# A change to a kernel

A Trainium2 kernel in raw Bass for eight cores. Each change is traced through the code before it is run; then its result is given, and at the end why.

## The inputs

From the reference program:

~~~python
D_MODEL = 1024
BATCH = 1
SEQ = 2048
DEPTH = 1
N_MEM = 256
GLA_HEADS = 4
GLA_DK = D_MODEL // 16
GLA_DV = D_MODEL // 8
GLA_RANK = 16
GLA_GATE_NORM = 16.0
GLA_CHUNK = 64
SB_HEADS = 4
SB_DH = D_MODEL // 16
SB_BLOCK = 128
SB_GROUPS = 8
MEM_HEADS = 4
MEM_DH = D_MODEL // 16
GLA_QK_W = GLA_HEADS * GLA_DK
GLA_V_W = GLA_HEADS * GLA_DV
SB_W = SB_HEADS * SB_DH
MEM_W = MEM_HEADS * MEM_DH
D_MIX = GLA_V_W + SB_W + MEM_W
SPLIT_NAMES = ("gla_q", "gla_k", "gla_v", "gla_gate", "gla_alpha",
               "sb_q", "sb_k", "sb_v", "sb_gate", "mem_q", "mem_gate")
SPLIT_SIZES = (GLA_QK_W, GLA_QK_W, GLA_V_W, GLA_V_W, GLA_RANK,
               SB_W, SB_W, SB_W, SB_W, MEM_W, MEM_W)
D_IN = 3088
ALPHA = (2.0 * DEPTH) ** 0.25
BETA = (8.0 * DEPTH) ** -0.25
LN_EPS = 1e-5
RMS_EPS = 1e-6
kernel_name = "gla_stickbreaking_memxattn_deepnorm_hybrid"
_drawn_inputs = setup_inputs
def setup_inputs(seed: int = 0) -> dict:
    key = jax.random.key(seed)
    ks = jax.random.split(key, 10)
    x = jax.random.normal(ks[0], (BATCH, SEQ, D_MODEL), jnp.float32)
    mem = jax.random.normal(ks[1], (BATCH, N_MEM, D_MODEL), jnp.float32)
    col_scale = np.full((D_IN,), D_MODEL ** -0.5, np.float32)
    off = 0
    for name, n in zip(SPLIT_NAMES, SPLIT_SIZES):
        if name in ("gla_v", "sb_v"):
            col_scale[off:off + n] *= BETA
        off += n
    w_in = jax.random.normal(ks[2], (DEPTH, D_MODEL, D_IN), jnp.float32) * jnp.asarray(col_scale)
    w_alpha2 = jax.random.normal(ks[3], (DEPTH, GLA_RANK, GLA_QK_W), jnp.float32) * GLA_RANK ** -0.5
    b_alpha = 0.1 * jax.random.normal(ks[4], (DEPTH, GLA_QK_W), jnp.float32)
    gla_norm_w = 1.0 + 0.02 * jax.random.normal(ks[5], (DEPTH, GLA_DV), jnp.float32)
    mkv_scale = np.concatenate([np.full((MEM_W,), D_MODEL ** -0.5, np.float32),
                                np.full((MEM_W,), D_MODEL ** -0.5 * BETA, np.float32)])
    w_mem_kv = jax.random.normal(ks[6], (DEPTH, D_MODEL, 2 * MEM_W), jnp.float32) * jnp.asarray(mkv_scale)
    w_out = jax.random.normal(ks[7], (DEPTH, D_MIX, D_MODEL), jnp.float32) * (D_MIX ** -0.5 * BETA)
    ln_g = 1.0 + 0.02 * jax.random.normal(ks[8], (DEPTH, D_MODEL), jnp.float32)
    ln_b = 0.02 * jax.random.normal(ks[9], (DEPTH, D_MODEL), jnp.float32)
    return {"x": x, "mem": mem, "w_in": w_in, "w_alpha2": w_alpha2, "b_alpha": b_alpha,
            "gla_norm_w": gla_norm_w, "w_mem_kv": w_mem_kv, "w_out": w_out,
            "ln_g": ln_g, "ln_b": ln_b}
def setup_inputs(seed=0):
    import zlib
    import numpy as np
    out = dict(_drawn_inputs(seed))
    spreads = {}
    factors = {'mem': 6.657,
     'b_alpha': 6.255,
     'gla_norm_w': 43.02,
     'w_mem_kv': 5.744,
     'ln_g': 8.984,
     'ln_b': 8.555}
    for name, (base, spread) in spreads.items():
        noise = np.random.default_rng([zlib.crc32(name.encode()), seed]).standard_normal(out[name].shape)
        drawn = base * np.exp(spread * noise) if base else spread * noise
        out[name] = __import__('jax').numpy.asarray(drawn.astype(out[name].dtype))
    for name, factor in factors.items():
        out[name] = (out[name] * factor).astype(out[name].dtype)
    return out
~~~

## The kernel

This version passes the check below. Parts that the changes do not touch are left out, as marked.

~~~python
import concourse.bass as bass
from concourse import mybir
from concourse.alu_op_type import AluOpType as ALU
from contextlib import ExitStack
F32 = mybir.dt.float32
F32R = mybir.dt.float32r
I32 = mybir.dt.int32
AX = mybir.AxisListType
ACT = mybir.ActivationFunctionType
CORES = 8
P = 128
T = 2048
D = 1024
KC = D // P
OWN = T // CORES
TILES = OWN // P
NPAIR = T // OWN
NPRE = NPAIR - 1
BANK = 512
N_MEM = 256
GLA_H, DK, DV, RANK = 4, 64, 128, 16
# ... lines 22 to 24 left out
W = PAIRS * P
MB = N_MEM // P
HW = SB_H * DH
SCALE = DH ** -0.5
GATE_NORM = 16.0
ALPHA = 2.0 ** 0.25
LN_EPS, RMS_EPS = 1e-5, 1e-6
# ... lines 32 to 40 left out
XQ = 4
GATE_COLS = [GG, GG + 2 * P, SG, MG]
X_OWN = 2
HALF, LO_ROW, BIAS_ROW = P // 2, 2 * RANK, 3 * RANK
STACK = HALF + BIAS_ROW + 1
W_EARLY = (GLA_H, GLA_H + 1)
# ... lines 47 to 50 left out
def three_passes(hi, lo, x_hi, x_lo):
    return ((hi, x_hi), (hi, x_lo), (lo, x_hi))
def project_own(nc, ins, ident, later, x_hi, x_lo, x_raw, wk, wvka, q_both, gate, gv, qs, att, kd, end_decay, mem_out, o_sb, state, scratch, units_ps, k_ps, block, sems):
    UNITS = ["gk", "ga", "gq", "mq", "sq", "gv0", "km", "vm", "sv", "sk"]
    ITEMS = ["gk0", "gk1", "gk2", "gk3", "ga", "gq0", "gq1", "mq", "sq", "gv0", "mem", "km", "vm", "wvka0", "wvka1", "wk", "next"]
    PIECES = {"gk": XQ, "gq": 2}
    MEM = 0
# ... lines 58 to 68 left out
    NB = 2
    with ExitStack() as ctx:
        sb = lambda n, s, d=F32: ctx.enter_context(nc.sbuf_tensor(n, s, d))
# ... lines 72 to 95 left out
        bank = ctx.enter_context(nc.psum_tensor("own_bank", [P, 5, BANK], F32))
# ... lines 97 to 129 left out
        def places(name):
            at = place[name]
# ... lines 132 to 169 left out
        def head_rows(h):
            return slice(h % 2 * DK, h % 2 * DK + DK)
# ... lines 172 to 189 left out
        def _(pool):
            nc.gpsimd.memset(places("ga")[0][:, 0:KC * P].bitcast(F32), 0.0).then_inc(pads_set, 1)
            pool.wait_ge(pads_set, 1)
            for pad in mq_pad:
                for half in range(2):
                    rows = slice((1 - half) * DH, (2 - half) * DH)
# ... lines 196 to 218 left out
        def _(act):
            load_table(nc, EXP_LN_SET)
            def round_item(name):
# ... lines 222 to 234 left out
                nc.scalar.activation(hi, raw, ACT.Copy).then_inc(rounded, 1)
            def take(name):
                act.wait_ge(acc_ready, unit_at[name] + 1)
                acc = of_unit(name)
                if name in TAKEN_BY_ACT:
                    if name == "vm":
                        last = nc.scalar.activation(vm, acc, ACT.Copy)
                    elif name == "gv0":
                        last = nc.scalar.activation(gv[:, :, 0:2 * P], acc, ACT.Copy)
                    else:
                        for a in range(2):
                            last = nc.scalar.activation(qk[:, :, W + a * P:W + (a + 1) * P],
                                                        acc[:, a, :].rearrange("p (s t) -> p s t", t=P), ACT.Copy)
                    last.then_inc(evacuated_act, 1)
                    return
                if name == "km":
                    last = nc.scalar.activation(km[0], acc, ACT.Copy)
                else:
                    to = q_both if name == "sq" else mq_pad[0]
                    for half in range(2):
                        rows = slice(half * DH, (half + 1) * DH)
                        last = nc.scalar.activation(to[rows, half::2, :], acc[rows], ACT.Copy)
                last.then_inc(act_taken, 1)
            def softplus():
# ... lines 259 to 262 left out
                nc.scalar.activation(view, view, ACT.Exp, scale=-1.0).then_inc(soft_exp, 1)
                act.wait_ge(soft_exp, 1)
                nc.scalar.activation(view, view, ACT.Ln, bias=1.0).then_inc(log_done, 1)
            def take_g(s):
                act.wait_ge(summed, PAIRS * (s + 1))
                nc.scalar.activation(fac[:, s, FROM_START, :].rearrange("p (a t) -> p a t", t=P),
                                     gsum[:, :, s * P:(s + 1) * P], ACT.Copy, scale=1.0 / GATE_NORM).then_inc(g_copied, 1)
            def factors(s):
# ... lines 271 to 273 left out
                nc.scalar.activation(fac[:, s], fac[:, s], ACT.Exp, scale=-1.0).then_inc(fac_done, 1)
            def exps(s):
                act.wait_ge(top_done, s + 1)
                for h in range(MEM_H):
                    scores = wide_ps[:, h // 2, h % 2 * N_MEM:(h % 2 + 1) * N_MEM]
                    last = nc.scalar.activation(probs[:, s, h, :], scores, ACT.Exp, bias=top[:, s, h:h + 1], scale=SCALE,
                                                accum_out=total[:, s, h:h + 1])
                last.then_inc(exp_done, 1)
            def copy_probs(s):
# ... lines 283 to 285 left out
                nc.scalar.activation(probsT[:, :, :].rearrange("p (b j) t -> p b j t", b=2),
                                     wide_ps.rearrange("p b (j t) -> p b j t", t=P), ACT.Copy
                                     ).then_inc(pt_done, 1)
            def spread_queries(s, b):
# ... lines 290 to 294 left out
                for l, c in list(enumerate(LEVELS))[2 * b:2 * b + 2]:
                    for half in range(2):
                        rows = slice(half * DK, (half + 1) * DK)
                        last = nc.scalar.activation(
                            spread[rows, l, :, half, :].rearrange("p a (b r) -> p a b r", r=c),
                            fac[rows, s, l, :].rearrange("p (a b u r) -> p a b u r", a=PAIRS, u=2, r=c)[:, :, :, 1, :], ACT.Copy)
                last.then_inc(spread_done, 1)
            for q in range(XQ):
                act.wait_ge(x_loaded[q], 16)
                (hi,), raw = x_quarter(q, x_hi)
                nc.scalar.activation(hi, raw, ACT.Copy).then_inc(x_rounded, 1)
# ... lines 306 to 338 left out
            nc.scalar.activation(kd[:, :], kd_ps, ACT.Copy).then_inc(natural, 1)
# ... lines 340 to 347 left out
        def _(dve):
# ... lines 349 to 352 left out
            def take(name):
# ... lines 354 to 358 left out
                if name in ("sq", "mq"):
                    hi, lo = (q_both, q_both) if name == "sq" else mq_pad
                    for half in range(2):
                        rows = slice(half * DH, (half + 1) * DH)
                        to = slice((1 - half) * DH, (2 - half) * DH) if name == "sq" else rows
# ... lines 364 to 374 left out
            def maxima(s):
# ... lines 376 to 379 left out
                nc.vector.tensor_scalar(top[:, s, :], top[:, s, :], -SCALE, None, ALU.mult).then_inc(top_done, 1)
            def take_memory(s):
# ... lines 382 to 385 left out
                nc.vector.tensor_tensor(mem_out[:, s, :].rearrange("p (h d) -> p h d", d=DH),
                                        mo_ps[:, s, :].rearrange("p (h d) -> p h d", d=DH),
                                        inverse[:, s, :].rearrange("p (h a) -> p h a", a=1).to_broadcast([P, MEM_H, DH]),
                                        ALU.mult).then_inc(mo_read, 1)
# ... lines 390 to 392 left out
            def multiply(s):
                dve.wait_ge(fac_done, s + 1)
                dve.wait_ge(*taken("gq"))
                for l, c in enumerate(LEVELS):
                    view = blocks(fac[:, s, l, :], c)
                    nc.vector.tensor_tensor(view, roles(s, c), view, ALU.mult)
                if s == 0:
                    nc.vector.tensor_tensor(fac[:, s, TO_END, :], qk[:, s, 0:W], fac[:, s, TO_END, :], ALU.mult)
                    nc.vector.tensor_copy(end_decay[:, :], fac[:, s, FROM_START, :].rearrange(
                        "p (a t) -> p a t", t=P)[:, :, P - 1:P].rearrange("p a b -> p (a b)"))
                nc.vector.tensor_tensor(qs[:, s, :], qk[:, s, W:2 * W], fac[:, s, FROM_START, :], ALU.mult).then_inc(m_done, 1)
            def overlay(s, first, end):
# ... lines 405 to 407 left out
                for l in range(first, end):
# ... lines 409 to 411 left out
                    if l == NL:
                        ins_ = nc.vector.copy_predicated(
                            att[:, s], ident[:, :].bitcast(I32).rearrange("p (h t) -> p h t", h=1).to_broadcast([P, GLA_H, P]),
                            kq_ps[:, s * GLA_H:(s + 1) * GLA_H].rearrange("p (h a) -> p h a", a=1).to_broadcast([P, GLA_H, P]))
                    else:
                        c, shape = LEVELS[l], "p (h b r) -> p h b r"
                        ins_ = nc.vector.copy_predicated(
                            att[:, s].rearrange("p h (b u r) -> p h b u r", u=2, r=c)[:, :, :, 1, :],
                            level_mask[:, l, :].bitcast(I32).rearrange(shape, h=1, r=c).to_broadcast([P, GLA_H, P // (2 * c), c]),
                            lev_ps(l // 2)[:, (l % 2) * W:(l % 2 + 1) * W].rearrange(shape, h=GLA_H, r=c))
# ... lines 422 to 438 left out
            for a in range(PAIRS):
                last = nc.vector.tensor_scalar(logit[:, a, :], logit_ps[:, a * OWN:(a + 1) * OWN], b2[:, a:a + 1], None, ALU.add)
# ... lines 441 to 447 left out
            for s in range(TILES):
                for a in range(PAIRS):
                    cols = slice(s * P, (s + 1) * P)
                    nc.vector.tensor_tensor_scan(gsum[:, a, cols], unit[:, :], soft[:, a, cols], 0.0, ALU.mult, ALU.add
# ... lines 452 to 469 left out
            nc.vector.tensor_tensor(same_token, qk[:, :, 0:W], qk[:, :, W:2 * W], ALU.mult).then_inc(same_done, 1)
# ... lines 471 to 478 left out
        def _(pe):
            def run(name, *between):
# ... lines 481 to 490 left out
                acc, at = units_ps[u % NB], MEM if name in ("km", "vm") else X_OWN
# ... lines 492 to 495 left out
                if name == "ga":
                    w = whi[:, 0:KC * P].rearrange("p (k c) -> p k c", c=P)
                    for k in range(KC):
                        for x in (x_hi, x_lo):
                            last = nc.tensor.matmul(acc[:, 0:OWN], w[:, k, :], x[:, at, k, :],
                                                    start=(k == 0 and x is x_hi), stop=(k == KC - 1 and x is x_lo))
                elif name == "gk":
                    for q in range(XQ):
                        pe.wait_ge(x_split, q + 1)
                        pe.wait_ge(*split_done(f"gk{q}"))
                        for a, n in ((a, n) for a in range(2) for n in range(KC // XQ)):
                            k, at_ = q * KC // XQ + n, (q * 2 + a) * KC // XQ + n
                            ws = (w[:, at_ * P:(at_ + 1) * P] for w in (whi, wlo))
                            for i, (w, x) in enumerate(three_passes(*ws, x_hi[:, at, k], x_lo[:, at, k])):
                                last = nc.tensor.matmul(acc[:, a * OWN:(a + 1) * OWN], w, x, start=(k == 0 and a == 0 and i == 0),
                                                        stop=(k == KC - 1 and a == 1 and i == 2), skip_group_check=True)
                elif name in ("vm", "gv0", "sv"):
                    for i in range(2):
                        for k in range(KC):
# ... lines 515 to 519 left out
                            for n, (w, x) in enumerate(three_passes(*ws, x_hi[:, at, k], x_lo[:, at, k])):
                                last = nc.tensor.matmul(acc[:, i * 2 * P:(i + 1) * 2 * P], x[:, i * P:(i + 1) * P], w,
                                                        start=(k == 0 and n == 0), stop=(k == KC - 1 and n == 2))
                else:
                    for a in range(2):
                        if a and name == "gq":
                            pe.wait_ge(*split_done("gq1"))
                        for k in range(KC):
                            work_before(a, k)
                            ws = (w[:, (a * KC + k) * P:(a * KC + k + 1) * P] for w in (whi, wlo))
                            for n, (w, x) in enumerate(three_passes(*ws, x_hi[:, at, k], x_lo[:, at, k])):
# ... lines 531 to 540 left out
            def scores(s):
# ... lines 542 to 544 left out
                for h in range(MEM_H):
                    out_ = wide_ps[:, h // 2, h % 2 * N_MEM:(h % 2 + 1) * N_MEM]
                    q = [m[:, h, s * P:(s + 1) * P] for m in mq_pad]
                    for n, (a, b) in enumerate(three_passes(*q, km[0][:, h // 2, :], km[1][:, h // 2, :])):
# ... lines 549 to 566 left out
            def level_bank(s, b):
# ... lines 568 to 571 left out
                for l in range(2 * b, min(2 * b + 2, NL)):
                    for a in range(PAIRS):
                        at = (l % 2) * W + a * P
                        last = nc.tensor.matmul(lev_ps(b)[:, at:at + P], fac[:, s, l, a * P:(a + 1) * P],
                                                spread[:, l, a, :, :].rearrange("p h r -> p (h r)"), start=True, stop=True)
                last.then_inc(lev_ready, 1)
            def keys_queries():
                pe.wait_ge(same_done, 1)
                for s in range(TILES):
                    for a in range(PAIRS):
                        at = s * GLA_H + 2 * a
                        last = nc.tensor.matmul(kq_ps[:, at:at + 2], same_token[:, s, a * P:(a + 1) * P], of_half[:, :],
# ... lines 584 to 609 left out
def stick_prefix(nc, ins, x_hi, x_lo, x_raw, wk, wvka, q_both, v_ps, kt_ps, ident, k_all, ga_all, o_sb, gate, w2_raw, w2, low_0, low_t, k_ps, block, sems, own):
# ... lines 611 to 616 left out
    OUT_STEPS = slice(0, 2), slice(2, 4)
    GATE_STEPS = [(LAST - 1, 0), (LAST - 1, 2), (LAST, 0), (LAST, 1), (LAST, 2)]
    with ExitStack() as ctx:
        sb = lambda n, s, d=F32: ctx.enter_context(nc.sbuf_tensor(n, s, d))
# ... lines 621 to 653 left out
        HEAD_ROWS = [(slice(half * DH, (half + 1) * DH), slice(half, None, 2)) for half in range(2)]
        QUARTERS = SB_H
        def turned(n):
            return [(i, i * P) for i in range(2)] if n < SB_H else [(slice(0, 2), 0)]
# ... lines 658 to 666 left out
        def quarter(j, h):
            ks = slice(h * KC // QUARTERS, (h + 1) * KC // QUARTERS)
# ... lines 669 to 680 left out
        def low_columns(b):
            cols = slice((b - 1) * BANK, min(b * BANK, NPRE * OWN - BANK))
            return cols, k_ps[0:RANK, 0:cols.stop - cols.start]
# ... lines 684 to 713 left out
        def _(pool):
# ... lines 715 to 729 left out
            for b in range(1, KC // 2):
# ... lines 731 to 733 left out
                cols, _ = low_columns(b)
                nc.gpsimd.tensor_copy(low_t[HALF:HALF + RANK, cols], low_t[0:RANK, cols].bitcast(F32)).then_inc(low_copied, 1)
            pool.wait_ge(low_copied, KC // 2 - 1)
        @block.scalar
        def _(act):
            def round_x(j, h):
# ... lines 740 to 743 left out
                nc.scalar.activation(hi, raw, ACT.Copy).then_inc(x_rounded, 1)
            def sigmoids(n):
# ... lines 746 to 752 left out
                nc.scalar.activation(beta[:, s], z, ACT.Sigmoid, scale=SCALE)
                nc.scalar.activation(keep[:, s], z, ACT.Sigmoid, scale=-SCALE).then_inc(sig_done, 1)
            def round_keys(j):
# ... lines 756 to 760 left out
                for rows, heads in HEAD_ROWS:
                    last = nc.scalar.activation(k_both[rows, j % 2, heads, :], kt_ps[rows, :].rearrange("p (a t) -> p a t", a=2), ACT.Copy)
                last.then_inc(kt_rounded, 1)
            def round_values(j):
# ... lines 765 to 771 left out
                nc.scalar.activation(v_both[:, j % 2, :, :, 0, :], v_ps[:, :].rearrange("p (i h d) -> p i h d", i=2, d=DH),
                                     ACT.Copy).then_inc(v_rounded, 1)
            def take_gla(j, i):
                act.wait_ge(k_ready, 2 * (j - 1) + i + 1)
                nc.scalar.activation(k_all[:, j - 1, i, :], k_ps[:, 0:HW], ACT.Copy)
                nc.scalar.activation(ga_all[:, j - 1, i, :], k_ps[:, HW:HW + RANK], ACT.Copy).then_inc(k_taken, 1)
            def round_wT(n):
# ... lines 779 to 781 left out
                for i, first in turned(n):
                    last = nc.scalar.activation(wT_words(0, n)[:, i, first:], turned_words()[:, i, first:], ACT.Copy)
                last.then_inc(wt_rounded, 1)
            def round_gate_weights(g):
# ... lines 786 to 790 left out
                nc.scalar.activation(hi, raw, ACT.Copy).then_inc(gw_rounded, 1)
            def round_low(b):
                act.wait_ge(low_turned, b + 1)
                cols, turned = low_columns(b)
                nc.scalar.activation(low_t[0:RANK, cols], turned, ACT.Copy).then_inc(low_rounded, 1)
            def move_output(act, c):
                heads = OUT_STEPS[c]
                act.wait_ge(av_done, SB_H * LAST + heads.stop)
                nc.scalar.activation(o_sb[0:DH, heads, :], ob[DH:2 * DH, heads, :], ACT.Copy).then_inc(o_moved, 1)
# ... lines 800 to 808 left out
            for n in range(NUNIT):
# ... lines 810 to 820 left out
                if n == NUNIT - 1:
# ... lines 822 to 824 left out
                    for i in range(2):
                        last = nc.scalar.activation(hi[:, i], raw[:, i], ACT.Copy)
# ... lines 827 to 836 left out
                if n == SB_H:
                    act.wait_ge(w2_loaded, 16)
                    nc.scalar.activation(w2[:, :], w2_raw[:, :], ACT.Copy).then_inc(w2_rounded, 1)
                if (j, h) == (LAST, 1):
                    act.wait_ge(low_set, 2)
                    act.wait_ge(low_turned, 1)
                    for rows in (slice(0, RANK), slice(HALF, HALF + RANK)):
                        last = nc.scalar.activation(low_0[rows, :], k_ps[0:RANK, :], ACT.Copy)
# ... lines 845 to 856 left out
        def _(dve):
# ... lines 858 to 874 left out
            def weights(n):
# ... lines 876 to 889 left out
                for t in range(TILES):
                    k = keep[:, ring, t, 0:seen(j, t)][:, ::-1]
                    last = nc.vector.tensor_tensor_scan(prod[:, s, t, 0:seen(j, t)][:, ::-1], k, k,
                                                        1.0 if j == 0 else before[:, t, :], ALU.mult, ALU.bypass)
# ... lines 894 to 896 left out
                for tiles in ([slice(t, t + 1) for t in range(TILES)] if j == 0 else [slice(0, TILES)]):
                    keys = seen(j, tiles.start)
                    last = nc.vector.tensor_tensor(prod[:, s, tiles, 1:keys + 1], beta[:, ring, tiles, 0:keys],
                                                   prod[:, s, tiles, 1:keys + 1], ALU.mult)
# ... lines 901 to 907 left out
            def sum_output(dve, c):
                dve.wait_ge(o_moved, c + 1)
                for h in range(SB_H)[OUT_STEPS[c]]:
                    last = nc.vector.tensor_tensor(o_sb[HEAD_ROWS[h % 2][0], h // 2 * 2, :], ob[0:DH, h, :], o_sb[0:DH, h, :], ALU.add)
                last.then_inc(o_summed, 1)
            def split_low(b):
                dve.wait_ge(low_rounded, b + 1)
                cols, turned = low_columns(b)
                nc.vector.tensor_tensor(low_t[LO_ROW:LO_ROW + RANK, cols], turned, low_t[0:RANK, cols].bitcast(F32), ALU.subtract
                                        ).then_inc(low_done, 1)
            def take_gate(g):
                dve.wait_ge(gate_sig, g + 1)
                for a in range(2):
                    view = gate_view(g)[:, a]
                    last = nc.vector.tensor_tensor(view, view, gate_bank(g)[:, a], ALU.mult)
# ... lines 923 to 971 left out
        def _(pe):
            def products(j):
# ... lines 974 to 978 left out
                def keys(a):
                    ops = [(w[:, k, :], x[:, k, :]) for k in range(KC) for w, x in three_passes(wk[0][:, a], wk[1][:, a], *xs)]
                    group(kt_ps[:, a * OWN:(a + 1) * OWN], ops, (kt_taken, j) if a == 0 else None, kt_ready if a else None)
                def by_token(out, i, cols, wait, signal):
                    ops = [(x[:, k, i * P:(i + 1) * P], w[:, k, cols]) for k in range(KC) for w, x in three_passes(*wvka, *xs)]
                    group(out, ops, wait, signal)
                def gla(i):
                    by_token(k_ps[:, 0:HW + RANK], i, slice(HW, VKA),
                             (k_taken, 2 * (j - 1) + i) if j > 1 or i else (own["overlaid"], own["overlays"]), k_ready)
                def values(i):
                    by_token(v_ps[:, i * HW:(i + 1) * HW], i, slice(0, HW), (v_taken, j) if i == 0 else None,
# ... lines 990 to 999 left out
            def gate_products(g):
# ... lines 1001 to 1003 left out
                for a in range(2):
                    ops = [op for k in range(KC) for op in three_passes(whi[:, a, k], wlo[:, a, k], x_hi[:, X_OWN, k], x_lo[:, X_OWN, k])]
                    for n, (w, x) in enumerate(ops):
                        first, last = n == 0, n == len(ops) - 1
# ... lines 1008 to 1018 left out
            def scores(n):
# ... lines 1020 to 1027 left out
                for t in range(TILES):
                    out, queries = zs[:, n % 2, t * OWN:(t + 1) * OWN], slice(t * P, (t + 1) * P)
# ... lines 1030 to 1032 left out
            def turn(n):
# ... lines 1034 to 1036 left out
                for i in range(2):
                    for t in range(i if n < SB_H else 0, TILES):
                        at = (i * TILES + t) * P
                        last = nc.tensor.transpose(tb[:, at:at + P], prod[:, n % PROD, t, 1 + i * P:1 + (i + 1) * P], ident[:])
                last.then_inc(w_turned, 1)
            def weighted_sum(n):
# ... lines 1043 to 1046 left out
                for i in range(2):
                    first = i * P if n < SB_H else 0
                    for part in range(2):
                        last = nc.tensor.matmul(ob[:, h, first:], v_both[:, j % 2, i, h, :, :].rearrange("p b d -> p (b d)"),
# ... lines 1051 to 1053 left out
                                                skip_group_check=True)
# ... lines 1055 to 1113 left out
def gla_prefix(nc, ins, x_hi, x_lo, x_words, wk, k_all, ga_all, ident, later, w2, low_0, low_t, low_words, k_ps, gate, gv, mem_out, o_sb, w_raw, w_early, late, loads, block, sems, stick):
    with ExitStack() as ctx:
        sb = lambda n, s, d=F32: ctx.enter_context(nc.sbuf_tensor(n, s, d))
# ... lines 1117 to 1123 left out
        g_hi, g_lo = own_parts(x_hi), own_parts(x_lo)
# ... lines 1125 to 1186 left out
        def _(act):
            def softplus(p, step=None):
# ... lines 1189 to 1195 left out
                if step in (None, 1):
                    act.wait_ge(abs_done, p + 1)
                    nc.scalar.activation(view, view, ACT.Exp, scale=-1.0).then_inc(exp_done, 1)
                if step in (None, 2):
                    act.wait_ge(exp_done, p + 1)
                    nc.scalar.activation(view, view, ACT.Ln, bias=1.0).then_inc(ln_done, 1)
            def round_la(p):
# ... lines 1203 to 1205 left out
                nc.scalar.activation(la_parts[0][:, p % 2], la[:, p % 2], ACT.Copy).then_inc(la_rounded, 1)
            def decays(p, i):
# ... lines 1208 to 1210 left out
                nc.scalar.activation(dec[:, p % 2, i, :], cum[:, 0:W], ACT.Exp, scale=1.0 / GATE_NORM).then_inc(dec_done, 1)
            def round_kd(p, *tile):
# ... lines 1213 to 1215 left out
                nc.scalar.activation(kd_hi[:, p % 2, *tile], dec[:, p % 2, *tile], ACT.Copy).then_inc(kd_rounded, 1)
            def round_x(p, i):
# ... lines 1218 to 1221 left out
                nc.scalar.activation(x_hi[:, p % 2, i], x_raw[p % 2][:, i], ACT.Copy).then_inc(x_rounded, 1)
# ... lines 1223 to 1245 left out
            for p in range(1, NPRE):
# ... lines 1247 to 1257 left out
                if p == NPRE - 3:
                    act.wait_ge(ahead_gated, 2)
                    act.wait_ge(v1_ready, 1)
                    nc.scalar.activation(g_hi[:, :, GLA_H:KC], gate[:, :, GLA_H:KC], ACT.Copy).then_inc(ahead_rounded, 1)
            act.wait_ge(wv_loaded, 16)
            act.wait_ge(m_done, NPRE - 1)
            nc.scalar.activation(wv0[0], wv_raw, ACT.Copy).then_inc(w_rounded, 1)
            for b in range(KC // 2):
                act.wait_ge(m_done, NPRE + b)
                nc.scalar.activation(mt_hi[:, b], mt[:, 2 * b:2 * b + 2, :], ACT.Copy).then_inc(mt_rounded, 1)
            act.wait_ge(later_loaded, 16 * len(loads))
            act.wait_ge(cum_ready, 2 * NPRE)
            for n, k in enumerate(W_EARLY):
                nc.scalar.activation(w_early[0][:, n], w_raw[:, k], ACT.Copy).then_inc(w_rounded, 1)
        @block.vector
        def _(dve):
# ... lines 1274 to 1282 left out
            def decay_keys(p, *tile):
                dve.wait_ge(dec_done, 2 - tile[0] if tile else 2 * p + 2)
                nc.vector.tensor_tensor(dec[:, p % 2, *tile], dec[:, p % 2, *tile], k_all[:, p, *tile], ALU.mult).then_inc(kd_done, 1)
# ... lines 1286 to 1293 left out
            def gate_ahead(first, parts):
                dve.wait_ge(stick["gate_taken"], len(GATE_COLS))
                view = gate[:, :, first:first + 2, :]
                for s in range(TILES):
                    last = nc.vector.tensor_tensor(view[:, s], parts[:, s], view[:, s], ALU.mult)
                last.then_inc(ahead_gated, 1)
            nc.vector.tensor_scalar(up_to_r[:, :], later[:, :], -1.0, 1.0, ALU.mult, ALU.add).then_inc(rounded_set, 1)
# ... lines 1301 to 1312 left out
            gate_ahead(GLA_H + 2, mem_ps.rearrange("p (s c) t -> p s c t", s=TILES))
# ... lines 1314 to 1320 left out
            for p in range(1, NPRE):
# ... lines 1322 to 1333 left out
                if p == 3:
                    dve.wait_ge(stick["o_summed"], 2)
                    gate_ahead(GLA_H, o_sb[:, 0::2, :].rearrange("p c (s t) -> p s c t", t=P))
                if p == NPRE - 3:
                    dve.wait_ge(ahead_rounded, 1)
                    nc.vector.tensor_tensor(g_lo[:, :, GLA_H:KC], gate[:, :, GLA_H:KC], g_hi[:, :, GLA_H:KC].bitcast(F32),
# ... lines 1340 to 1352 left out
            for half in range(2):
                rows = slice(half * DK, (half + 1) * DK)
# ... lines 1355 to 1358 left out
        def _(pe):
            def logits(p):
# ... lines 1361 to 1369 left out
                for i in range(2):
                    at = (first + i) * P
                    last = nc.tensor.matmul(logit[p % 2][:, i * W:(i + 1) * W], low[:, at:at + P], w2[:, :],
                                            start=True, stop=True)
                last.then_inc(logit_ready, 1)
            def sums(p, i):
# ... lines 1376 to 1381 left out
                ops = [(later_r, part[:, p % 2, i, :]) for part in la_parts]
                if p or not i:
                    before = (p % 2, 1) if not i else ((p - 1) % 2, 0)
                    ops += [(up_to_r, part[:, before[0], before[1], :]) for part in la_parts]
                for n, (a, b) in enumerate(ops):
                    last = nc.tensor.matmul(cum[:, 0:W], a[:, :], b, start=(p == 0 and i == 1 and n == 0), stop=(n == len(ops) - 1),
                                            skip_group_check=True)
                last.then_inc(cum_ready, 1)
            def outer(p, i, ks):
                pe.wait_ge(*((x_split, 2 * (p - 1) + i + 1) if p else (stick["near_split"], i + 1)))
                pe.wait_ge(kd_split, p + 2 if p else 2 - i)
                for k in ks:
# ... lines 1394 to 1396 left out
                    cols = slice(k * P, (k + 1) * P)
                    ops = three_passes(x_hi[:, p % 2, i, cols], x_lo[:, p % 2, i, cols], kd_hi[:, p % 2, i, :], kd_lo[:, p % 2, i, :])
                    for n, (x, kd) in enumerate(ops):
                        last = nc.tensor.matmul(mt[:, k, :], x, kd, start=(p == 0 and i == 1 and k % 2 == 0 and n == 0),
                                                stop=(p == NPRE - 1 and i == 1 and k % 2 == 1 and n == 2),
                                                skip_group_check=True)
# ... lines 1403 to 1406 left out
            def own_values(i, ks=range(KC)):
# ... lines 1408 to 1410 left out
                for k in ks:
                    cols = slice(k * 2 * P, (k + 1) * 2 * P)
                    for n, (w, x) in enumerate(three_passes(wv1[0][:, cols], wv1[1][:, cols], own_hi[:, k], own_lo[:, k])):
# ... lines 1414 to 1455 left out
            for k in range(KC):
                if k % 2 == 0:
                    pe.wait_ge(mt_split, k // 2 + 1)
                for a, words in enumerate((wv0, wv1)):
                    rows = slice(a * P, (a + 1) * P)
                    cols = [w[:, k * 2 * DV:(k + 1) * 2 * DV] for w in words]
                    for n, (m, w) in enumerate(three_passes(mt_hi[:, k // 2, k % 2, rows], mt_lo[k // 2][:, k % 2, rows], *cols)):
                        last = nc.tensor.matmul(s_ps[:, a, :], m, w, start=(k == 0 and a == 0 and n == 0),
                                                stop=(k == KC - 1 and a == 1 and n == 2), skip_group_check=True)
# ... lines 1465 to 1479 left out
def finish_own(nc, ident, gate, gv, qs, att, kd, end_decay, o_sb, k_all, x_hi, x_lo, wk, w_raw, w_early, late, x_own, nw, ln_w, ln_c, out, block, prefix):
    AHEAD = range(GLA_H, KC)
    BEHIND = range(GLA_H)
    W_ORDER = [*AHEAD, *BEHIND]
    EARLY = len(W_EARLY)
    with ExitStack() as ctx:
        sb = lambda n, s, d=F32: ctx.enter_context(nc.sbuf_tensor(n, s, d))
        sem = lambda n: ctx.enter_context(nc.semaphore(n))
        last_place = late["mt_hi"][:, :, :, :].rearrange("p b k c -> p (b k c)").rearrange("p (n d) -> p n d", d=D)
        hi_places = [*(w[:, :, :, :].rearrange("p a k c -> p (a k c)").rearrange("p (n d) -> p n d", d=D) for w in wk), last_place]
        lo_places = [x[:, 0:2].rearrange("p s k t -> p (s k t)").rearrange("p (n d) -> p n d", d=D) for x in (x_hi, x_lo)]
        def w_parts(k):
            n = W_ORDER.index(k)
            if n < EARLY:
                return [w[:, n] for w in w_early]
            n -= EARLY
            return hi_places[n // 2][:, n % 2], lo_places[n // GLA_H][:, n % GLA_H]
        state = state_of(k_all)
        square_sum = sb("square_sum", [P, TILES, GLA_H])
        rms = sb("rms", [P, TILES, GLA_H])
        newton = sb("newton", [P, 2, TILES, 2 * GLA_H])
# ... lines 1501 to 1507 stand in the diff
        gated = gate
        bank = ctx.enter_context(nc.psum_tensor("mix_bank", [P, 8, BANK], F32))
        y_ps = lambda s, c: bank[:, 2 * s + c, :]
        o_bank = (bank[:, 5, :], bank[:, 7, :])
        st_ps = bank[:, 7, 0:PAIRS * DV]
        turned_bank = (4, 6)
        w_rounded, w_split = sem("wo_rounded"), sem("wo_split")
        consts_set = sem("consts_set")
        o_ready, st_ready, st_done = sem("o_ready"), sem("st_ready"), sem("st_done")
        squared, mean_ln, rms_done, refined, o_read = (sem(n) for n in ("squared", "mean_ln", "rms_done", "rms_refined", "o_read"))
        mt_ready, gated_done, hi_done, lo_done = (sem(n) for n in ("mt_ready", "gated_done", "hi_done", "lo_done"))
        y_ready, y_read, stats_done, aggregated, var_ln, rstd_done, dev_refined, scaled, weighted, shifted, final, out_stored, act_refined = (
# ... lines 1520 to 1525 stand in the diff
        def head_rows(h):
            return slice(h % 2 * DK, h % 2 * DK + DK)
        @block.gpsimd
        def _(pool):
            pool.wait_ge(scaled, 1)
            nc.gpsimd.tensor_tensor(y[:, 0, :], y[:, 0, :], ln_c[:, :], ALU.add).then_inc(shifted, 1)
        @block.scalar
        def _(act):
            def round_w(first, end):
                for k in W_ORDER[first:end]:
                    nc.scalar.activation(w_parts(k)[0], w_raw[:, k, :], ACT.Copy).then_inc(w_rounded, 1)
            def root_mean_square(s):
                act.wait_ge(o_ready, s + 1)
                for h in range(GLA_H):
                    last = nc.scalar.activation(mixed[:, s, h * DV:(h + 1) * DV], o_bank[s][:, h * DV:(h + 1) * DV], ACT.Square,
                                                scale=SCALE, accum_out=square_sum[:, s, h:h + 1])
                last.then_inc(squared, 1)
                act.wait_ge(squared, s + 1)
                nc.scalar.activation(rms[:, s, :], square_sum[:, s, :], ACT.Ln, bias=eps[:, 0:1], scale=1.0 / DV).then_inc(mean_ln, 1)
                act.wait_ge(mean_ln, s + 1)
                nc.scalar.activation(rms[:, s, :], rms[:, s, :], ACT.Exp, scale=-0.5).then_inc(rms_done, 1)
            def round_gated(s):
                act.wait_ge(gated_done, s + 1)
                nc.scalar.activation(g_hi[:, s, 0:GLA_H], gated[:, s, 0:GLA_H], ACT.Copy).then_inc(hi_done, 1)
            def deviation(s):
                act.wait_ge(aggregated, s + 1)
                nc.scalar.activation(rstd[:, s:s + 1], mean_var[:, s, 1:2], ACT.Ln, bias=eps[:, 1:2]).then_inc(var_ln, 1)
                act.wait_ge(var_ln, s + 1)
                nc.scalar.activation(rstd[:, s:s + 1], rstd[:, s:s + 1], ACT.Exp, scale=-0.5).then_inc(rstd_done, 1)
            act.wait_ge(prefix["s_ready"], 1)
            round_w(EARLY, 6)
            act.wait_ge(consts_set, 3)
            root_mean_square(0)
            round_w(6, 7)
            root_mean_square(1)
            round_w(7, KC)
            round_gated(0)
# ... lines 1563 to 1576 stand in the diff
            nc.scalar.activation(y[:, 0, :], y[:, 0, :], ACT.Copy, scale=rstd[:, 0:1]).then_inc(scaled, 1)
            deviation(1)
            act.wait_ge(rstd_done, 2)
            refine_last()
            act.wait_ge(shifted, 1)
            act.dma_start(out[0], y[:, 0, :]).then_inc(out_stored, 16)
            for half in range(2):
                act.wait_ge(final, half + 1)
                act.dma_start(out[1, :, HALVES[half]], y[:, 1, HALVES[half]]).then_inc(out_stored, 16)
            act.wait_ge(out_stored, 48)
        @block.vector
        def _(dve):
            nc.vector.memset(eps[:, 0:1], RMS_EPS).then_inc(consts_set, 1)
            nc.vector.memset(eps[:, 1:2], LN_EPS).then_inc(consts_set, 1)
            nc.vector.memset(eps[:, 2:3], 1.5).then_inc(consts_set, 1)
            def update_state():
                dve.wait_ge(st_ready, 1)
                for a in range(PAIRS):
                    for half in range(2):
                        rows, cols = slice(half * DK, (half + 1) * DK), slice(half * DV, (half + 1) * DV)
                        last = nc.vector.scalar_tensor_tensor(state[rows, 1, a, cols], state[rows, 0, a, cols], end_decay[rows, a:a + 1],
                                                              st_ps[rows, a * DV:(a + 1) * DV], ALU.mult, ALU.add)
                last.then_inc(st_done, 1)
            def split_w(first, end):
                for n in range(first, end):
                    dve.wait_ge(w_rounded, n - EARLY + 1)
                    k = W_ORDER[n]
                    split_weights(nc.vector, k).then_inc(w_split, 1)
            def refine(n, step, counter, root, value, scale, addend):
                width = root.shape[-1]
                v, a = newton[:, n, step, 0:width], newton[:, n, step, GLA_H:GLA_H + width]
                at = step * 4
                nc.vector.tensor_scalar(v, value, scale, addend, ALU.mult, ALU.add).then_inc(counter, 1)
                nc.vector.scalar_tensor_tensor(a, root, -0.5, root, ALU.mult, ALU.mult).then_inc(counter, 1)
                dve.wait_ge(counter, at + 2)
                nc.vector.tensor_tensor(a, a, v, ALU.mult).then_inc(counter, 1)
                dve.wait_ge(counter, at + 3)
                nc.vector.scalar_tensor_tensor(root, a, 1.5, root, ALU.add, ALU.mult).then_inc(counter, 1)
                dve.wait_ge(counter, at + 4)
            def take_gla(s):
                dve.wait_ge(rms_done, s + 1)
                refine(0, s, refined, rms[:, s, :], square_sum[:, s, :], 1.0 / DV, RMS_EPS)
                nc.vector.scalar_tensor_tensor(
                    mixed[:, s, :].rearrange("p (h d) -> p h d", d=DV), o_bank[s].rearrange("p (h d) -> p h d", d=DV),
                    SCALE, rms[:, s, :].rearrange("p (h a) -> p h a", a=1).to_broadcast([P, GLA_H, DV]),
                    ALU.mult, ALU.mult).then_inc(o_read, 1)
            def gating(s):
                dve.wait_ge(mt_ready, s + 1)
                nc.vector.scalar_tensor_tensor(gated[:, s, 0:GLA_H, :], bank[:, turned_bank[s], :].rearrange("p (c t) -> p c t", t=P),
                                               nw[:, 0:1], gate[:, s, 0:GLA_H, :], ALU.mult, ALU.mult).then_inc(gated_done, 1)
            def lower_part(s):
                dve.wait_ge(hi_done, s + 1)
                nc.vector.tensor_tensor(g_lo[:, s, 0:GLA_H], gated[:, s, 0:GLA_H], g_hi[:, s, 0:GLA_H].bitcast(F32), ALU.subtract
# ... lines 1630 to 1644 stand in the diff
                    return
                dve.wait_ge(rstd_done, s + 1)
                refine(1, s, dev_refined, rstd[:, s:s + 1], mean_var[:, s, 1:2], 1.0, LN_EPS)
            dve.wait_ge(prefix["gate_taken"], len(GATE_COLS))
            update_state()
            split_w(EARLY, 6)
            take_gla(0)
            split_w(6, 7)
            take_gla(1)
            gating(0)
            split_w(7, KC)
            lower_part(0)
            gating(1)
            lower_part(1)
            residual(0, 0)
            residual(0, 1)
# ... lines 1661 to 1668 stand in the diff
                                               ALU.mult, ALU.add).then_inc(final, 1)
        @block.tensor
        def _(pe):
            def add_to_state():
                for h in range(GLA_H):
                    at = h // 2 * P + h % 2 * DK
                    last = nc.tensor.matmul(st_ps[head_rows(h), h // 2 * DV:(h // 2 + 1) * DV], kd[:, at:at + DK],
                                            gv[:, 0, h * DV:(h + 1) * DV], start=True, stop=True)
                last.then_inc(st_ready, 1)
            def attend(s):
                pe.wait_ge(*((st_done, 1) if s else (prefix["s_done"], 2)))
                for a in range(PAIRS):
                    nc.tensor.matmul(o_bank[s][:, a * 2 * DV:(a + 1) * 2 * DV], qs[:, s, a * P:(a + 1) * P], state[:, s, a, :],
                                     start=(a == 0), stop=False, skip_group_check=True)
                for h in range(GLA_H):
                    last = nc.tensor.matmul(o_bank[s][:, h * DV:(h + 1) * DV], att[:, s, h, :], gv[:, s, h * DV:(h + 1) * DV],
                                            start=False, stop=(h == GLA_H - 1), skip_group_check=True)
                last.then_inc(o_ready, 1)
            def turn_mixed(s):
                pe.wait_ge(o_read, s + 1)
# ... lines 1689 to 1701 stand in the diff
            pe.wait_ge(prefix["ahead_split"], 1)
# ... lines 1703 to 1719 stand in the diff
    "w_k": (P, 2 * D), "w_vka": (2, P, KC // 2 * VKA), "w_decay": (STACK, GLA_H * DK), "w_alpha2": (2 * RANK, GLA_H * DK),
    "gla_norm_w": (1, DV), "w_out": (P, KC, D), "ln_g": (1, D), "ln_b": (1, D),
}
def hybrid_layer(nc, ins, out):
    with ExitStack() as ctx:
        tensor = lambda c, n, s, d=F32: c.enter_context(nc.sbuf_tensor(n, s, d))
        two = lambda c, n, s: [tensor(c, f"{n}_{part}", s, F32R) for part in ("hi", "lo")]
        sb = lambda n, s: tensor(ctx, n, s)
        ident, later = sb("ident", [P, P]), sb("later", [P, P])
        w2_raw = sb("w2_raw", [STACK, GLA_H * DK])
        w2_parts = ctx.enter_context(nc.sbuf_tensor("w2_parts", [STACK, GLA_H * DK], F32R))
        low_0 = ctx.enter_context(nc.sbuf_tensor("low_0", [STACK, BANK], F32R))
        low_words = ctx.enter_context(nc.sbuf_tensor("low_words", [P, NPRE * OWN - BANK], F32R))
        low_t = low_words[0:STACK]
        gate = sb("gate", [P, TILES, KC, P])
        gv = sb("gv", [P, TILES, GLA_H * DV])
        qs = sb("qs", [P, TILES, W])
        att = sb("att", [P, TILES, GLA_H, P])
        kd, end_decay = sb("kd", [P, W]), sb("end_decay", [P, PAIRS])
# ... lines 1739 to 1762 left out
        x_own = sb("x_own", [P, TILES, D])
# ... lines 1764 to 1768 left out
        loads = [*((w_raw[:, k:k + quarter], ins["w_out"][:, k:k + quarter]) for k in (4, 6, 0, 2)), (x_own[:, :, :], ins["x_own"]),
# ... lines 1770 to 1773 left out
        finish_own(nc, ident, gate, gv, qs, att, kd, end_decay, o_sb, k_all, x_hi, x_lo, wk, w_raw, w_early, late, x_own, nw, ln_w, ln_c, out, block, prefix)
# ... lines 1775 to 1780 left out
def lay_out(inputs):
# ... lines 1782 to 1786 left out
    cols = lambda at, n: w_in[:, at:at + n]
    vka = np.concatenate([cols(SV, HW), cols(GK, HW), cols(GA, RANK)], axis=1)
    w_decay = np.zeros((STACK, GLA_H * DK), a["w_alpha2"].dtype)
# ... lines 1790 to 1794 left out
    gk = by_quarter(chunks(cols(GK, 2 * P)), 2)
    shared = {
        "w_decay": w_decay,
        "w_own": np.stack([chunks(cols(c, 2 * P)) for c in D_COLS.values()]),
        "w_gate": np.stack([chunks(cols(c, 2 * P)) for c in GATE_COLS]),
        "w_mem": np.stack([chunks(w_kv[:, 0:HW]), rows(w_kv[:, HW:2 * HW]).reshape(P, 2 * D)]),
        "w_gv": np.stack([rows(cols(GV + n * 2 * P, 2 * P)).reshape(P, 2 * D) for n in range(2)]),
        "w_ga": np.concatenate([rows(cols(GA, RANK)).reshape(P, KC * RANK), a["b_alpha"][0].reshape(PAIRS, P).T], axis=1),
        "w_k": chunks(cols(SK, HW)),
# ... lines 1804 to 1810 left out
    for c in range(CORES):
# ... lines 1812 to 1814 left out
        own = {"x_gk": np.concatenate([by_quarter(xT[0], 1), gk], axis=2), "xT": xT[1:], "x_pre": np.stack(by_tile[1:]), "x_own": by_tile[0]}
# ... lines 1816 to 1824 left out
~~~

## The check

Each version is built for the chip and then run in the instruction-level simulator with its race detector on. The run must end, and the outputs must be finite and agree with the reference within bounds. A version can fail by a data race, a semaphore race, a deadlock, NaN or inf, wrong values, a read of memory that it has not written, or a refusal by the build. The simulator fills memory that was never written with NaN and refuses most reads of bytes that still belong to an earlier tile.

## Change 1, to the kernel above

~~~diff
--- before.py
+++ after.py
@@ -1501,7 +1501,7 @@
         mixed = o_sb[:, :, :].rearrange("p h t -> p (h t)").rearrange("p (s c) -> p s c", s=TILES)
         eps = sb("eps", [P, 3])
         g_hi, g_lo = own_parts(x_hi), own_parts(x_lo)
-        stats = sb("stats", [P, TILES, 2, 6])
+        stats = mixed[:, 0, 0:TILES * 4 * 6].rearrange("p (s c k) -> p s c k", s=TILES, c=4)
         mean_var = sb("mean_var", [P, TILES, 2])
         rstd = sb("rstd", [P, TILES])
         y = x_own
@@ -1520,6 +1520,11 @@
             sem(n) for n in ("y_ready", "y_read", "stats_done", "aggregated", "var_ln", "rstd_done", "dev_refined", "scaled",
                              "weighted", "shifted", "final", "out_stored", "act_refined"))
         HALVES = slice(0, D // 2), slice(D // 2, D)
+        PIECES = HALVES, (HALVES[0], slice(D // 2, D * 3 // 4), slice(D * 3 // 4, D))
+        COUNTED = D // 2, D // 4
+        def y_of(s, cols):
+            at = cols.start % (D // 2)
+            return o_bank[0][:, 0:D // 4] if (s, cols) == (1, PIECES[1][2]) else y_ps(s, cols.start // (D // 2))[:, at:at + cols.stop - cols.start]
         def split_weights(engine, k):
             hi, lo = w_parts(k)
             return engine.tensor_tensor(lo, w_raw[:, k, :], hi.bitcast(F32), ALU.subtract)
@@ -1563,14 +1568,12 @@
             round_gated(1)
             deviation(0)
             def refine_last():
-                root, var, a = rstd[:, 1:2], newton[:, 1, 1, 0:1], newton[:, 1, 1, GLA_H:GLA_H + 1]
-                nc.scalar.activation(var, mean_var[:, 1, 1:2], ACT.Identity, bias=eps[:, 1:2]).then_inc(act_refined, 1)
+                root, a = rstd[:, 1:2], newton[:, 1, 1, GLA_H:GLA_H + 1]
                 nc.scalar.activation(a, root, ACT.Copy, scale=root).then_inc(act_refined, 1)
+                act.wait_ge(act_refined, 1)
+                act.wait_ge(aggregated, TILES + 1)
+                nc.scalar.activation(a, a, ACT.Identity, scale=newton[:, 1, 1, 0:1], bias=eps[:, 2:3]).then_inc(act_refined, 1)
                 act.wait_ge(act_refined, 2)
-                nc.scalar.activation(a, a, ACT.Copy, scale=var).then_inc(act_refined, 1)
-                act.wait_ge(act_refined, 3)
-                nc.scalar.activation(a, a, ACT.Identity, scale=-0.5, bias=eps[:, 2:3]).then_inc(act_refined, 1)
-                act.wait_ge(act_refined, 4)
                 nc.scalar.activation(root, root, ACT.Copy, scale=a).then_inc(act_refined, 1)
             act.wait_ge(dev_refined, 4)
             act.wait_ge(weighted, 1)
@@ -1630,15 +1633,19 @@
                                         ).then_inc(lo_done, 1)
             def residual(s, c):
                 dve.wait_ge(y_ready, 2 * s + c + 1)
-                cols = HALVES[c]
-                nc.vector.scalar_tensor_tensor(y[:, s, cols], x_own[:, s, cols], ALPHA, y_ps(s, c), ALU.mult, ALU.add
+                cols = PIECES[s][c]
+                nc.vector.scalar_tensor_tensor(y[:, s, cols], x_own[:, s, cols], ALPHA, y_of(s, cols), ALU.mult, ALU.add
                                                ).then_inc(y_read, 1)
                 dve.wait_ge(y_read, 2 * s + c + 1)
-                nc.vector.bn_stats(stats[:, s, c, :], y[:, s, cols]).then_inc(stats_done, 1)
+                for n in range(cols.start // COUNTED[s], cols.stop // COUNTED[s]):
+                    nc.vector.bn_stats(stats[:, s, n, :], y[:, s, n * COUNTED[s]:(n + 1) * COUNTED[s]]).then_inc(stats_done, 1)
             def weight(s):
-                dve.wait_ge(stats_done, 2 * s + 2)
-                nc.vector.bn_aggr(mean_var[:, s, :], stats[:, s].rearrange("p c k -> p (c k)")).then_inc(aggregated, 1)
+                dve.wait_ge(stats_done, (2, 6)[s])
+                nc.vector.bn_aggr(mean_var[:, s, :], stats[:, s, 0:D // COUNTED[s]].rearrange("p c k -> p (c k)")).then_inc(aggregated, 1)
                 dve.wait_ge(aggregated, s + 1)
+                if s == TILES - 1:
+                    nc.vector.tensor_scalar(newton[:, 1, 1, 0:1], mean_var[:, s, 1:2], -0.5, -0.5 * LN_EPS, ALU.mult, ALU.add
+                                            ).then_inc(aggregated, 1)
                 nc.vector.scalar_tensor_tensor(y[:, s, :], y[:, s, :], mean_var[:, s, 0:1], ln_w[:, :], ALU.subtract, ALU.mult
                                                ).then_inc(weighted, 1)
                 if s == TILES - 1:
@@ -1661,8 +1668,9 @@
             weight(0)
             residual(1, 0)
             residual(1, 1)
+            residual(1, 2)
             weight(1)
-            dve.wait_ge(act_refined, 5)
+            dve.wait_ge(act_refined, 3)
             dve.wait_ge(weighted, 2)
             for half in range(2):
                 nc.vector.scalar_tensor_tensor(y[:, 1, HALVES[half]], y[:, 1, HALVES[half]], rstd[:, 1:2], ln_c[:, HALVES[half]],
@@ -1689,13 +1697,14 @@
                 for c in range(GLA_H):
                     last = nc.tensor.transpose(bank[:, turned_bank[s], c * P:(c + 1) * P], mixed[:, s, c * P:(c + 1) * P], ident[:])
                 last.then_inc(mt_ready, 1)
-            def project(s, c, k):
+            def project(s, cols, k):
                 n = W_ORDER.index(k)
-                if s == 0 and c == 0 and n >= EARLY:
+                if s == 0 and cols.start == 0 and n >= EARLY:
                     pe.wait_ge(w_split, n - EARLY + 1)
-                ops = three_passes(g_hi[:, s, k, :], g_lo[:, s, k, :], *(w[:, HALVES[c]] for w in w_parts(k)))
+                ops = three_passes(g_hi[:, s, k, :], g_lo[:, s, k, :], *(w[:, cols] for w in w_parts(k)))
                 for i, (g, w) in enumerate(ops):
-                    last = nc.tensor.matmul(y_ps(s, c), g, w, start=(n == 0 and i == 0), stop=(n == KC - 1 and i == 2))
+                    last = nc.tensor.matmul(y_of(s, cols), g, w, start=(n == 0 and i == 0),
+                                            stop=(n == KC - 1 and i == 2), skip_group_check=(s == TILES - 1))
                 if n == KC - 1:
                     last.then_inc(y_ready, 1)
             add_to_state()
@@ -1703,17 +1712,21 @@
             pe.wait_ge(prefix["w_split"], EARLY + 1)
             for n, k in enumerate(AHEAD):
                 for s in range(TILES):
-                    for c in range(2):
-                        project(s, c, k)
+                    for cols in PIECES[s]:
+                        if n > 1 or (s, cols) != (1, PIECES[1][2]):
+                            project(s, cols, k)
                     if n == 0:
                         attend(s)
                 if 1 <= n <= TILES:
                     turn_mixed(n - 1)
+                if n == 1:
+                    for early in AHEAD[0:2]:
+                        project(1, PIECES[1][2], early)
             for s in range(TILES):
                 pe.wait_ge(lo_done, s + 1)
-                for c in range(2):
+                for cols in PIECES[s]:
                     for k in BEHIND:
-                        project(s, c, k)
+                        project(s, cols, k)
 SHAPES = {
     "x_gk": (XQ, P, D), "xT": (NPRE, P, KC, OWN), "memT": (P, KC, N_MEM), "x_pre": (NPRE, P, 2, D), "x_own": (P, TILES, D),
     "w_own": (len(D_COLS), P, 2 * D), "w_gate": (len(GATE_COLS), P, 2 * D), "w_mem": (2, P, 2 * D), "w_gv": (2, P, 2 * D), "w_ga": (P, KC * RANK + PAIRS),
~~~

### Trace

1. The hunks in order.
 (a) `stats` becomes a view of `mixed[:, 0, 0:48]`, shape [P, 2, 4, 6], instead of its own [P, 2, 2, 6] buffer.
 (b) `PIECES`, `COUNTED` and `y_of` are added; `y_of` touches PSUM banks 0 to 3 and columns 0:256 of bank 5.
 (c) `refine_last` on ScalarE drops two instructions and waits for `aggregated` 3.
 (d) `residual` works by piece, with one or two `bn_stats` each; `weight` waits for 2 or 6, and for s = 1 adds a `tensor_scalar` into `newton[:, 1, 1, 0:1]`.
 (e) `residual(1, 2)` is added, and the final wait on `act_refined` becomes 3.
 (f) `project` takes a slice, writes `y_of`, and skips the group check for s = 1.
 (g) The PE loops run over pieces, with the third piece of tile 1 delayed for k = 4, 5.

2. Shape and name of `stats`. `mixed` is `o_sb` viewed as "p (s c)" with s = 2. `move_output` and `gate_ahead` show four heads of OWN = 256 columns, so c = 512 and 48 columns fit. The view has 2·4·6 = 48 elements. `mixed` is assigned two lines above it. Tile 0 uses floats 0:12 and tile 1 uses 24:48, and the two do not overlap. The shape is consistent.

3. Can a `bn_stats` overwrite `mixed[:, 0]` while it is still needed?
 - The readers are the four transposes of `turn_mixed(0)`. The writers are ScalarE's Square outputs and `take_gla(0)`.
 - The first new write is in `residual(0, 0)`, after `dve.wait_ge(y_ready, 1)`. That increment sits on the tile 0, k = 3 matmul, which PE issues after all AHEAD work and so after both `turn_mixed` calls. The Trainium skill's TensorE page states that MATMULs start and complete in program order, and a transpose is a MATMUL, so the transposes have read their input.
 - The Square writes precede `squared`, then `rms_done`, which `take_gla(0)` waits for. The `take_gla(0)` write increments `o_read`, PE waits for it, and `y_ready` follows.
 - Earlier users of `o_sb` precede the Square writes that the unchanged code already makes. The alias is ordered by `y_ready`.

4. `bn_stats` counts, by hand.
 - s = 0, COUNTED 512: columns 0:512 give range(0, 1), n = 0; 512:1024 gives range(1, 2), n = 1. `stats_done` reaches 2.
 - s = 1, COUNTED 256: 0:512 gives n = 0, 1; 512:768 gives n = 2; 768:1024 gives n = 3. `stats_done` reaches 6.
 - `(2, 6)[s]` matches both. `weight(0)` precedes `residual(1, 0)` on the same queue, so no later increment can satisfy its wait early.
 - `bn_aggr` reads `stats[:, s, 0:D // COUNTED[s]]`: two records for tile 0, four for tile 1. All records within a tile cover equal counts, and each was written before it is read. Each `bn_stats` reads at most 512 columns, as before.

5. `y_ready` and `y_read`. PE increments at n = 7 once per piece: 2 for tile 0 and 3 for tile 1, in order (0,0), (0,1), (1,0), (1,1), (1,2). The waits 2s + c + 1 are 1, 2, 3, 4, 5. The early calls use k = 4, 5, which are n = 0, 1, and do not increment. `y_read` is waited at the same values after one increment per residual. `weight(1)` overwrites `y[:, 1, :]` only after `stats_done` 6, so every `bn_stats` read is finished.

6. `y_of` addressing. Tile 0: banks 0 and 1, 0:512 each. Tile 1, 0:512: bank 2. Tile 1, 512:768: start % 512 = 0, width 256, bank 3. Tile 1, 768:1024: `o_bank[0][:, 0:256]`, bank 5. The tuple comparison on slices singles out only (1, slice(768, 1024)); tile 0's slice(512, 1024) differs. Output widths equal the weight slice widths. Each output fits one bank.

7. Is bank 5 free when piece (1, 2) first writes it?
 - At n = 0 the loop skips the piece; `attend(0)` fills bank 5. At n = 1 it is skipped again, then `turn_mixed(0)` waits for `o_read` 1, then the two early calls run.
 - `o_read` 1 comes from the `scalar_tensor_tensor` that reads `o_bank[0]`. ScalarE's reads of it finished before `squared` 1, on which `rms_done` and hence that instruction depend.
 - `take_gla(1)` uses bank 7; `gating` uses banks 4 and 6. No other engine touches bank 5 until `residual(1, 2)`, after `y_ready` 5, when PE has no more matmuls. While DVE reads banks 2 and 3 PE writes bank 3 or 5 only after moving on from the bank read. There is no collision.

8. Accumulation for piece (1, 2). The order is k = 4 (`start` at its first pass), 5, 6 at n = 2, 7 at n = 3, then 0 to 3 with `stop` at k = 3. All eight chunks appear once. The PSUM page of the Trainium skill says `first_mm` clears the whole bank on the written quadrants; the only other group there, `attend(0)`, ended with `stop` and has been read. Banks 2 and 3 each hold one group of tile 1. `attend(1)` starts in bank 7 and cannot clear bank 5. The sum is complete, and the old attention values are overwritten by the start pass.

9. Weight readiness. `project` waits only for s = 0 and `cols.start == 0`. For n = 2, 3 tile 0's first piece runs before tile 1's. k = 4, 5 are `w_early`, covered by the prefix `w_split` wait. For k = 0 to 3, tile 0's first piece waits for 3 to 6 before any other piece. `HALVES[0].start` is 0, so the condition still fires. Nothing is read unsplit.

10. The Newton step for tile 1.
 - DVE: `bn_aggr` makes `aggregated` 2, DVE waits for 2, and `tensor_scalar` writes -0.5·var - 0.5·eps, incrementing to 3. Its target is `newton[:, 1, 1, 0]`; `refine(1, 0, ...)` uses `newton[:, 1, 0, ...]`, and ScalarE's `a` is at index 4.
 - ScalarE: after `rstd_done` 2, a = r² (`act_refined` 1); it waits for 1 and for `aggregated` 3; a = a·v + 1.5 (2); it waits for 2; r = r·a (3). That is r(1.5 - 0.5(var + eps)r²), the same formula.
 - `eps[:, 2:3]` is covered by `consts_set` 3. Scale and bias are [P, 1] fp32 SBUF operands, legal for ScalarE.

11. Could a wait be met by the wrong increment, or starve? `deviation(1)` waits for `aggregated` 2, which only `bn_aggr` for tile 1 can supply, since DVE waits for 2 before issuing the third increment. DVE then issues the weighting without waiting for ScalarE, and only afterwards waits for `act_refined` 3; there are exactly three increments. ScalarE's `weighted` 1 comes from `weight(0)`. There is no cycle. The removed waits for 3 and 4 belonged to removed instructions.

12. Weighing. No fault was found. The riskiest accesses are the first PE write into bank 5, closed by `pe.wait_ge(o_read, s + 1)` in `turn_mixed(0)`, and `stats` over `mixed[:, 0]`, closed by `dve.wait_ge(y_ready, ...)` with in-order PE completion. Counts and values agree. What remains is how the builder treats the `stats` view and regrouped PSUM; the printed lines give no ground for refusal. The forecast is a pass.

Verdict before the run: it passes the check (chance of passing: 92 in 100).

### Result

The version passed the check.

## Why change 1 passed

A near version failed with a data race:

~~~text
PsumBankConflict: PSUM bank conflict (core 0): DVE READ(mix_bank) and the earlier PE WRITE(mix_bank) both use PSUM bank 3, partitions 0-31, and nothing orders them: the earlier instruction is PE instruction #2770 and engine DVE is only synchronized with PE instructions through #2758.
Prior Instruction I-5124 :  PE Matmult out=[dt.float32@mix_bank_set+1792:[[4096, 128], [1, 256]]] in=[dt.float32r@mt_hi_set+1792:[[2048, 128], [1, 256]], dt.float32r@x_lo_set+5504:[[6144, 128], [1, 128]]] start_tensor_calc=False stop_tensor_calc=True tile_size=(128, 128) tile_position=(0, 0)  update:S[y_ready]++1
[cut]
~~~

From that version to this one:

~~~diff
--- before.py
+++ after.py
@@ -1523,5 +1523,7 @@
         PIECES = HALVES, (HALVES[0], slice(D // 2, D * 3 // 4), slice(D * 3 // 4, D))
         COUNTED = D // 2, D // 4
-        y_of = lambda s, cols: y_ps(s, cols.start // (D // 2))[:, cols.start % (D // 2):(cols.stop - 1) % (D // 2) + 1]
+        def y_of(s, cols):
+            at = cols.start % (D // 2)
+            return o_bank[0][:, 0:D // 4] if (s, cols) == (1, PIECES[1][2]) else y_ps(s, cols.start // (D // 2))[:, at:at + cols.stop - cols.start]
         def split_weights(engine, k):
             hi, lo = w_parts(k)
@@ -1711,10 +1713,14 @@
             for n, k in enumerate(AHEAD):
                 for s in range(TILES):
-                    for cols in HALVES:
-                        project(s, cols, k)
+                    for cols in PIECES[s]:
+                        if n > 1 or (s, cols) != (1, PIECES[1][2]):
+                            project(s, cols, k)
                     if n == 0:
                         attend(s)
                 if 1 <= n <= TILES:
                     turn_mixed(n - 1)
+                if n == 1:
+                    for early in AHEAD[0:2]:
+                        project(1, PIECES[1][2], early)
             for s in range(TILES):
                 pe.wait_ge(lo_done, s + 1)
~~~

The easiest place to break is the moment VectorE evacuates tile 1's middle piece. `residual(1, 1)` starts at `y_ready` 4, while PE goes straight on to the four BEHIND chunks of the third piece, 4 × 3 = 12 matmuls, with nothing holding them back. The line that keeps this right is `return o_bank[0][:, 0:D // 4] if (s, cols) == (1, PIECES[1][2]) else ...`: the third piece lies in bank 5 and the middle one in bank 3.

In the near version the lambda sent columns 768:1024 to bank 3, columns 256:512. The message's output offset 1792 is 3 × 512 + 256. Its PE #2770 increments `y_ready`, and VectorE was synchronized through #2758, exactly 12 matmuls earlier. The part of the message shown does not print the DVE instruction, but the counts fix it: only tile 1's second and third pieces are read from bank 3, and `residual(1, 2)` waits for `y_ready` 5, the increment of #2770 itself. The read is therefore the `scalar_tensor_tensor` of `residual(1, 1)`.

The columns are disjoint, but the deciding rule, in the message and the Trainium skill's PSUM page, goes by bank and quadrant, not by address. Moving to bank 5 also needs the loop hunk. That bank holds `attend(0)` first, so k = 4 and 5 of the third piece are delayed until `turn_mixed(0)` has waited for `o_read` 1, and the `start` at k = 4 then replaces the old data. A run on the chip: not run.

The trace in hindsight. The forecast was right. Step 7 decided it: it places the third piece in bank 5, asks when bank 5 is free, and checks which banks PE writes while VectorE reads banks 2 and 3. Steps 6 and 8 supply the addressing and the single `start` per group. Recounted: `y_ready` waits 1 to 5, `stats_done` 6, `w_split` waits 3 to 6 for k = 0 to 3, `act_refined` 3. One detail is false: step 2 puts the assignment of `mixed` two lines above `stats`, but it stands three lines above, with `eps` and `g_hi, g_lo` between; the order of definition holds, so nothing rests on it. Step 12 ranks the first write into bank 5 and the `stats` alias as riskiest, while the near run points to the bank read by `residual(1, 1)`, which step 7 had closed in one sentence. The doubt in step 12 about how the builder treats the view and the regrouped PSUM is settled by the pass.

To carry over. When an output is cut into pieces so that VectorE can evacuate one while TensorE still accumulates the next, check that consecutive pieces lie in different PSUM banks, and if one borrows another bank, that its first matmul follows the wait for that bank's last reader.
